# A change to a kernel

A Trainium2 kernel in raw Bass. Each change is traced through the code before it is run; then its result is given, and at the end why.

## The inputs

From the reference program:

~~~python
D_MODEL = 1024
BATCH = 1
SEQ = 1024
DEPTH = 1
POOL_WINDOWS = (2, 4, 8, 16)
POOL_GROUPS = len(POOL_WINDOWS)
POOL_WIDTH = D_MODEL
POOL_GROUP_DIM = POOL_WIDTH // POOL_GROUPS
SSM_EXPAND = 2
SSM_INNER = SSM_EXPAND * D_MODEL
SSM_HEAD_DIM = 64
SSM_HEADS = SSM_INNER // SSM_HEAD_DIM
SSM_GROUPS = 8
SSM_HEADS_PER_GROUP = SSM_HEADS // SSM_GROUPS
SSM_STATE = 128
SSM_CONV = 4
SSM_CHUNK = 128
SSM_CONV_DIM = SSM_INNER + 2 * SSM_GROUPS * SSM_STATE
SSM_NORM_GROUP = SSM_INNER // SSM_GROUPS
N_BRANCHES = 2
SPLITS = (
    POOL_WIDTH,
    POOL_WIDTH + SSM_INNER,
    POOL_WIDTH + SSM_INNER + SSM_CONV_DIM,
    POOL_WIDTH + SSM_INNER + SSM_CONV_DIM + SSM_HEADS,
    POOL_WIDTH + SSM_INNER + SSM_CONV_DIM + SSM_HEADS + D_MODEL,
)
IN_COLS = POOL_WIDTH + SSM_INNER + SSM_CONV_DIM + SSM_HEADS + N_BRANCHES * D_MODEL
PEER_HEADS = 8
PEER_KEYS = 128
PEER_EXPERTS = PEER_KEYS * PEER_KEYS
PEER_QUERY = 256
PEER_HALF = PEER_QUERY // 2
PEER_TOPK = 16
def setup_inputs(seed: int = 0) -> dict:
    key = jax.random.key(seed)
    ks = jax.random.split(key, 20)
    f32 = jnp.float32
    nrm = lambda k, shape, scale: jax.random.normal(k, shape, f32) * scale
    dt0 = jnp.exp(jax.random.uniform(ks[6], (DEPTH, SSM_HEADS), f32)
                  * (math.log(0.1) - math.log(0.001)) + math.log(0.001))
    return {
        "x": nrm(ks[0], (BATCH, SEQ, D_MODEL), 1.0),
        "w_in": nrm(ks[1], (DEPTH, D_MODEL, IN_COLS), D_MODEL ** -0.5),
        "pool_w": nrm(ks[2], (DEPTH, POOL_GROUPS, POOL_GROUP_DIM, POOL_GROUP_DIM), POOL_GROUP_DIM ** -0.5),
        "pool_scale": 1.0 + nrm(ks[3], (DEPTH, POOL_WIDTH), 0.02),
        "conv_w": nrm(ks[4], (DEPTH, SSM_CONV, SSM_CONV_DIM), SSM_CONV ** -0.5),
        "conv_b": nrm(ks[5], (DEPTH, SSM_CONV_DIM), 0.02),
        "dt_bias": dt0 + jnp.log(-jnp.expm1(-dt0)),
        "a_log": jnp.log(jax.random.uniform(ks[7], (DEPTH, SSM_HEADS), f32, 1.0, 16.0)),
        "d_skip": 1.0 + nrm(ks[8], (DEPTH, SSM_HEADS), 0.02),
        "ssm_norm_w": 1.0 + nrm(ks[9], (DEPTH, SSM_INNER), 0.02),
        "ssm_out": nrm(ks[10], (DEPTH, SSM_INNER, D_MODEL), SSM_INNER ** -0.5),
        "w_out": nrm(ks[11], (DEPTH, D_MODEL, D_MODEL), D_MODEL ** -0.5 * DN_BETA),
        "ln1_g": 1.0 + nrm(ks[12], (DEPTH, D_MODEL), 0.02),
        "ln1_b": nrm(ks[13], (DEPTH, D_MODEL), 0.02),
        "w_q": nrm(ks[14], (DEPTH, D_MODEL, PEER_HEADS * PEER_QUERY), D_MODEL ** -0.5),
        "sub_keys": nrm(ks[15], (DEPTH, 2, PEER_KEYS, PEER_HALF), PEER_HALF ** -0.5),
        "expert_u": nrm(ks[16], (DEPTH, PEER_EXPERTS, D_MODEL), D_MODEL ** -0.5),
        "expert_v": nrm(ks[17], (DEPTH, PEER_EXPERTS, D_MODEL), DN_BETA),
        "ln2_g": 1.0 + nrm(ks[18], (DEPTH, D_MODEL), 0.02),
        "ln2_b": nrm(ks[19], (DEPTH, D_MODEL), 0.02),
    }
def setup_inputs(seed=0):
    import zlib
    import numpy as np
    out = dict(_drawn_inputs(seed))
    spreads = {}
    factors = {'pool_scale': 3.237, 'd_skip': 3.517, 'ssm_norm_w': 2.791, 'ln2_g': 2.907, 'ln2_b': 2.842}
    for name, (base, spread) in spreads.items():
        noise = np.random.default_rng([zlib.crc32(name.encode()), seed]).standard_normal(out[name].shape)
        drawn = base * np.exp(spread * noise) if base else spread * noise
        out[name] = __import__('jax').numpy.asarray(drawn.astype(out[name].dtype))
    for name, factor in factors.items():
        out[name] = (out[name] * factor).astype(out[name].dtype)
    return out
~~~

## The kernel

This version passes the check below. Parts that the changes do not touch are left out, as marked.

~~~python
from contextlib import ExitStack
import concourse.bass as bass
from concourse import mybir
ALU = mybir.AluOpType
ACT = mybir.ActivationFunctionType
AX = mybir.AxisListType
F32 = mybir.dt.float32
U32 = mybir.dt.uint32
BF16 = mybir.dt.bfloat16
ds = bass.ds
P = 128
SEQ = 1024
D = 1024
KD = D // P
T = 256
NT = T // P
CHUNK = (1, 1, 2, 2, 2)
# ... lines 18 to 22 left out
INNER = 2 * D
HEADS = 32
HD = 64
GROUPS = 8
HG = HEADS // GROUPS
GW = HG * HD
TAPS = 4
PH = 8
KEYS = 128
TOPK = 16
# ... lines 33 to 39 left out
NEG = -1e30
LOWEST = -3.4028234663852886e38
RING = 4
AJ = 4
BA, BC, BW, BD = 8 * AJ, 12, 4, 8
BLOCKS = BA + BC + BW + BD
MA, MC, MW, MD = 12, 8, 4, 8
TA, TW, TD = 12, 4, 8
# ... lines 48 to 102 left out
MAIN_AT = ordinals(made_main, AJ * MA + MC + MW + MD)
TURN_AT = ordinals(made_turn, AJ * TA + TW + TD)
# ... lines 105 to 150 left out
def build(nc, x, xt, wblocks, wdt, poolw, pscale, convw, convb, dtb, alog, dskip, normw,
          ln1g, ln1b, ln2g, ln2b, subkt, eu, ev, euv, out):
    with ExitStack() as ctx:
        def sb(name, shape, dt=F32):
            return ctx.enter_context(nc.sbuf_tensor(name, shape, dt))
        def pb(name):
            return ctx.enter_context(nc.psum_tensor(name, [P, 512], F32))
        def sem(name):
            return ctx.enter_context(nc.semaphore(name))
        main = pb("main0"), pb("main1")
        turn = pb("turn0"), pb("turn1")
        ybank = pb("ybank")
        stbank = pb("stbank")
# ... lines 164 to 167 left out
        wdt_s = sb("wdt_s", [P, KD, HEADS])
        subk = sb("subk", [P, 2, KEYS])
        lng2, lnb2 = sb("lng2", [P, D]), sb("lnb2", [P, D])
        cw = sb("cw", [P, AJ * 4 * 2, TAPS])
        cbias = sb("cbias", [P, AJ * 4 * 2])
        psc = sb("psc", [P, KD])
        nw = sb("nw", [P, INNER // P])
        dtb_s, a_s = sb("dtb_s", [P, HEADS]), sb("a_s", [P, HEADS])
        dsk = sb("dsk", [P, INNER // P])
# ... lines 177 to 185 stand in the diff
        craw = craw_ln1[:, :].rearrange("p (b a t) -> p b a t", b=2, a=2)
        lng1 = craw_ln1[:, 0:D]
        cdiag = sb("cdiag", [P, 2, TAPS, P])
        cbs = cdiag[:, 0, :, :]
        lnb1 = cdiag[:, :, :, :].rearrange("p a k l -> p (a k l)")
        ctail = sb("ctail", [P, AJ * 4 * 2, 3])
        early = sb("early", [P, 2 * KD * P])
        xs = early[:, 0:4 * T].rearrange("p (c t) -> p c t", c=4)
        xtok = early[:, 4 * T:4 * T + NT * 512].rearrange("p (t c) -> p t c", t=NT)
        hT = early[:, :].rearrange("p (k t) -> p k t", k=KD)
        BT, CT = sb("BT", [P, 2, T]), sb("CT", [P, 2, T])
        btok = sb("btok", [P, NT, 256])
        zy = sb("zy", [P, 2 * NT * 512])
        zs = zy[:, 0:NT * 512].rearrange("p (t c) -> p t c", t=NT)
        yg = zy[:, NT * 512:].rearrange("p (t c) -> p t c", t=NT)
        xres = zy[:, :].rearrange("p (t c) -> p t c", t=NT)
        ptail = sb("ptail", [P, KD, HALO])
        merged = sb("merged", [P, KD, T])
        state = sb("state", [P, INNER])
        lexp = sb("lexp", [P, 2, HG, P])
        gps, asb = (lexp[:, b, :, :].rearrange("p h l -> p (h l)").rearrange("p (a t) -> p a t", a=2) for b in range(2))
        pooled = asb
        mm = sb("mm", [P, 2, HG, P])
        praw = mm[:, :, :, :].rearrange("p b h l -> p (b h l)")[:, 0:2 * (HALO + T)].rearrange("p (a t) -> p a t", a=2)
        scr = sb("scr", [P, 4 * (HALO + T)])
        psa, psb = (scr[:, a * 2 * (HALO + T):(a + 1) * 2 * (HALO + T)].rearrange("p (a t) -> p a t", a=2) for a in range(2))
        xd, xdd = (scr[:, a * 2 * GW:(a + 1) * 2 * GW].rearrange("p (b n) -> p b n", b=2) for a in range(2))
        yt1, yt2 = sb("yt1", [P, GW]), sb("yt2", [P, GW])
        NTH = NT * HEADS
# ... lines 215 to 221 stand in the diff
        late = sb("late", [P, INNER // P * T])
        yT = late[:, :].rearrange("p (k t) -> p k t", k=INNER // P)
        qT = late[:, 0:1024].rearrange("p (b s t) -> p b s t", b=2, s=2)
        ssb = late[:, 1024:2048].rearrange("p (b r n) -> p b r n", b=2, r=4)
        picked = late[:, 2048:2048 + TOPK * NCAND]
        snext = late[:, 3608:3608 + 2 * KEYS].rearrange("p (s n) -> p s n", s=2)
        bm = late[:, 2976:2976 + 128].rearrange("p (u k) -> p u k", u=8)
# ... lines 229 to 233 left out
        mflat = merged[:, :, :].rearrange("p k t -> p (k t)")
# ... lines 235 to 241 left out
        hb = [sb(f"hb{b}", [P, NT, D]) for b in range(2)]
        stats, mv = sb("stats", [P, NT, 2, 6]), sb("mv", [P, NT, 2])
        lstd = sb("lstd", [P, NT])
        lrst = sb("lrst", [P, NT])
# ... lines 246 to 251 left out
        both += [late[:, 0:2 * D], late[:, 2 * D:4 * D], early[:, :], merged[:, :, :].rearrange("p k t -> p (k t)"), zy[:, :],
# ... lines 253 to 259 left out
        const_dma = sem("const_dma")
        const_made = sem("const_made")
        dve_ready = sem("dve_ready")
        a_made = sem("a_made")
        w_ready = [sem(f"w_ready{r}") for r in range(RING)]
        block_done = sem("block_done")
        xt_ready = sem("xt_ready")
        pw_ready = sem("pw_ready")
        xres_ready = sem("xres_ready")
        main_free = sem("main_free")
        w_made = sem("w_made")
        turn_ready = sem("turn_ready")
        turn_free = sem("turn_free")
        conv_raw = sem("conv_raw")
        conv_first, conv_sum, conv_out = sem("conv_first"), sem("conv_sum"), sem("conv_out")
# ... lines 275 to 281 stand in the diff
        ddiag_ready, gated = sem("ddiag_ready"), sem("gated")
        rms_sqrt, rms_rstd = sem("rms_sqrt"), sem("rms_rstd")
        yn_ready = sem("yn_ready")
        pair_merged = sem("pair_merged")
        ln1_var, ln1_std, h_ready = sem("ln1_var"), sem("ln1_std"), sem("h_ready")
        topk_done = sem("topk_done")
        sm_in, sm_exp = sem("sm_in"), sem("sm_exp")
        idx_ready = sem("idx_ready")
        row_ready = [sem(f"row_ready{r}") for r in range(ROWS)]
        both_ready = [sem(f"both_ready{r}") for r in range(BOTHS)]
        dot_done = sem("dot_done")
        row_free, row_free_pe = sem("row_free"), sem("row_free_pe")
        hact_ready, vdiag_ready, vsum_read = sem("hact_ready"), sem("vdiag_ready"), sem("vsum_read")
        gelu_ready = sem("gelu_ready")
        ln2_var, ln2_std, out_ready, out_done = (sem(n) for n in ("ln2_var", "ln2_std", "out_ready", "out_done"))
        BANKS = 2
        TURNED = 10
        STATE = 1
        NCONST = 10
        def spread(ap, n):
            s = list(ap.shape)
            return ap.unsqueeze(len(s)).to_broadcast(s + [n])
        def heads(table, t, j, gg):
            return table[:, ds(t * HEADS + j * 2 * HG + gg * HG, HG)]
# ... lines 306 to 315 left out
        def turns(c, m):
            return TURN_AT[c + m // len(TURN_AT[0])][m % len(TURN_AT[0])]
        def scans(c, j, s):
            return 2 * AJ * FIRST[c] + 2 * CHUNK[c] * j + s
        def emptied(eng, c, m):
            eng.wait_ge(main_free, mains(c, m) + BANKS)
        def unturned(eng, c, m):
            eng.wait_ge(turn_free, turns(c, m) + BANKS)
        def conv_tile(n):
            return (xs[:, 0:2, :], xs[:, 2:4, :], BT, CT)[n]
# ... lines 326 to 343 left out
        def _(sp):
            def load_blocks(c, b):
                for r in range(RING):
                    sp.wait_ge(block_done, c * BLOCKS + b + r + 1)
                    sp.dma_start(ring[r][:, :, :], wblocks[ds(b + r, 1), :, :].rearrange("o p (k n) -> (o p) k n", k=KD)
# ... lines 349 to 351 left out
            def load_constants():
                for dst_, src in ((wdt_s[:, :, :], wdt), (dtb_s[:, :], dtb.to_broadcast([P, HEADS])),
                                  (a_s[:, :], alog.to_broadcast([P, HEADS])), (cw[:, :, :], convw),
                                  (cbias[:, :], convb), (psc[:, :], pscale), (nw[:, :], normw),
                                  (dsk[:, :], dskip), (subk[:, :, :], subkt),
                                  (lng2[:, :], ln2g.to_broadcast([P, D]))):
                    sp.dma_start(dst_, src).then_inc(const_dma, 16)
            def load_xt(c):
                sp.dma_start(xT[:, :, 0:CHUNK[c] * P], xt[:, :, ds(FIRST[c] * P, CHUNK[c] * P)]).then_inc(xt_ready, 16)
            def superchunk(c):
                for j in range(AJ):
                    load_blocks(c, j * 8)
                    if j:
                        sp.wait_ge(turn_ready, turns(c, (j - 1) * TA + 3) + TURNED)
                    elif c:
                        sp.wait_ge(turn_ready, turns(c - 1, 3 * TA + 3) + TURNED)
                    sp.dma_start(pw[:, :, :], poolw[ds(j, 1), :, :, :].rearrange("o p k n -> (o p) k n")
# ... lines 369 to 372 left out
                sp.wait_ge(turn_ready, turns(c, AJ * TA) + TURNED)
                sp.dma_start(xres[:, 0:CHUNK[c], :], x[ds(FIRST[c] * P, CHUNK[c] * P), :].rearrange("(t p) d -> p t d", p=P)).then_inc(xres_ready, 16)
                sp.dma_start(lng1, ln1g.to_broadcast([P, D])).then_inc(xres_ready, 16)
                sp.dma_start(lnb1, ln1b.to_broadcast([P, D])).then_inc(xres_ready, 16)
# ... lines 377 to 382 left out
            load_xt(0)
            for c in range(NC - 1):
                superchunk(c)
                load_xt(c + 1)
                rest(c)
            superchunk(NC - 1)
            rest(NC - 1)
# ... lines 390 to 396 stand in the diff
            pool.affine_select(out=ident[:, :], in_=ident[:, :], compare_op=ALU.not_equal, fill=1.0, base=0,
# ... lines 398 to 405 stand in the diff
                pool.iota(pfix[:, w, :], pattern=[[1, 16]], base=1, channel_multiplier=0,
                          allow_small_or_imprecise_dtypes=True).then_inc(const_made, 1)
            for n, (table, q, _, _) in enumerate(ORDER):
                (c, _, u), k = where(q), q % TOPK
                r = n % ROWS
                if table == 0 and k == 0 and u in (0, 4):
# ... lines 412 to 434 left out
        def _(pe):
            def block_in(c, turns, n):
                pe.wait_ge(w_ready[n % RING], (c * (BLOCKS // RING) + turns + n // RING + 1) * 16)
                return ring[n % RING]
            def bank(c, m, n):
                pe.wait_ge(main_free, mains(c, m + n) + 1)
                return main[mains(c, m + n) % BANKS]
            def turn_bank(c, m, n):
                pe.wait_ge(turn_free, turns(c, m + n) + 1)
                return turn[turns(c, m + n) % BANKS]
# ... lines 445 to 457 left out
            def dt_product(c):
                pe.wait_ge(xt_ready, (c + 1) * 16)
                pe.wait_ge(st_used, scans(c, 0, 0) + STATE)
                for t in range(CHUNK[c]):
                    for k in range(KD):
                        last = pe.matmul(stbank[:, 256 + t * HEADS:256 + (t + 1) * HEADS], xT[:, k, t * P:(t + 1) * P],
                                         wdt_s[:, k, :], start=(k == 0), stop=(k == KD - 1))
                last.then_inc(dt_proj, 1)
            def dt_sums(c):
                pe.wait_ge(adt_ready, c + 1)
                nth = CHUNK[c] * HEADS
# ... lines 469 to 483 stand in the diff
                pe.wait_ge(m_done, n + 3)
                pe.wait_ge(y_free, n + 1)
                if s >= 2:
# ... lines 487 to 497 stand in the diff
                                     skip_group_check=True)
                last.then_inc(y_ready, 1)
                pe.wait_ge(st_used, n + STATE)
                pe.matmul(stbank[:, 0:GW], btok[:, t, gg * P:(gg + 1) * P], xdd[:, s % 2, :],
                          start=True, stop=True).then_inc(st_ready, 1)
            def convolve(c, j, n):
                pe.wait_ge(conv_raw, (c - FILL) * 4 * AJ + j * 4 + n + 1)
                dst_ = turn_bank(c, j * TA, CONV[n])
# ... lines 506 to 510 left out
                last.then_inc(turn_ready, 1)
            def sum_row(q):
# ... lines 513 to 520 left out
                for half in range(2):
                    last = pe.matmul(vbank[half][:, :], vdiag[:, n % DIAGS, :], r[:, half * 512:(half + 1) * 512],
                                     start=first, stop=False, skip_group_check=True)
# ... lines 524 to 531 left out
            def front_a1(c, j, blocks):
                o = place(c, j * PA)
                tc = CHUNK[c] * P
                for n in blocks:
                    until(o((0, 2, 4, 6, 9, 13, 16)[n]))
                    w = block_in(c, j * (8 // RING), n)
                    dst_ = bank(c, j * MA, n)
# ... lines 539 to 541 left out
                    if n == 4:
                        pe.wait_ge(pw_ready, (c * AJ + j + 1) * 16)
                        pe.wait_ge(pool_done, c * AJ + j + 1)
                        dst_ = turn_bank(c, j * TA, 2)
# ... lines 546 to 549 left out
                        last.then_inc(turn_ready, 1)
            def front_a2(c, j):
                o = place(c, j * PA)
                nt = CHUNK[c]
                until(o(19))
                if c >= FILL:
                    unturned(pe, c, j * TA + 2)
                else:
                    pe.wait_ge(conv_out, (c * AJ + j) * 4 + 2)
                for t in range(nt):
                    dst_ = turn_bank(c, j * TA, 5 + t)
                    for ct in range(4):
                        last = pe.transpose(dst_[:, ct * P:(ct + 1) * P], xs[:, ct, t * P:(t + 1) * P], ident[:, :])
                    last.then_inc(turn_ready, 1)
                if c >= FILL:
                    unturned(pe, c, j * TA + 5)
                else:
                    pe.wait_ge(conv_out, (c * AJ + j) * 4 + 4)
                dst_ = turn_bank(c, j * TA, 7)
                for t in range(nt):
                    for ct in range(2):
                        last = pe.transpose(dst_[:, t * 256 + ct * P:t * 256 + (ct + 1) * P],
                                            BT[:, ct, t * P:(t + 1) * P], ident[:, :])
                last.then_inc(turn_ready, 1)
                for t in range(nt):
                    dst_ = turn_bank(c, j * TA, 8 + t)
                    for gg in range(2):
# ... lines 577 to 584 stand in the diff
                        scan_scores(c, j, s + 1)
                    until(o((22, 25, 28, 30)[s]))
                    scan_outputs(c, j, s)
                    if s == 0:
                        w = block_in(c, j * (8 // RING), 7)
                        tokens(c, bank(c, j * MA, 9), w, xT).then_inc(block_done, 1)
            def front_a3(c, j):
                until(step(c, (j + 1) * PA + 3))
                pe.wait_ge(yn_ready, c * AJ + j + 1)
                for gg in range(2):
                    dst_ = turn_bank(c, j * TA, 10 + gg)
                    for ct in range(2):
                        for t in range(CHUNK[c]):
                            last = pe.transpose(dst_[:, (ct * CHUNK[c] + t) * P:(ct * CHUNK[c] + t + 1) * P],
                                                yg[:, t, gg * GW + ct * P:gg * GW + (ct + 1) * P], ident[:, :])
                    last.then_inc(turn_ready, 1)
            def front_pair(c, q):
# ... lines 602 to 604 left out
                dst_ = bank(c, AJ * MA, 2 * q)
                channels(c, dst_, w, xT).then_inc(block_done, 1)
                if q == 0:
                    front_a3(c, AJ - 1)
                    unturned(pe, c, AJ * TA)
                until(o(3))
                lo, hi = block_in(c, BA // RING, 3 * q + 1), block_in(c, BA // RING, 3 * q + 2)
                dst_ = bank(c, AJ * MA, 2 * q + 1)
# ... lines 613 to 618 left out
            def front_w(c):
                o = place(c, ATW)
                pe.wait_ge(pair_merged, (c + 1) * 4)
                for t in range(CHUNK[c]):
                    for half in range(2):
                        until(o(4 * t + 2 * half))
                        dst_ = bank(c, AJ * MA + MC, 2 * t + half)
                        for n in range(2):
                            w = block_in(c, (BA + BC) // RING, 2 * half + n)
                            for k in range(KD):
                                last = pe.matmul(dst_[:, n * 256:(n + 1) * 256], merged[:, k, t * P:(t + 1) * P], w[:, k, :],
                                                 start=(k == 0), stop=(k == KD - 1))
                        last.then_inc(w_made, 1)
                    if t == CHUNK[c] - 1:
                        pe.wait_ge(w_made, 2 * FIRST[c + 1])
                        pe.sem_inc(block_done, BW)
# ... lines 635 to 638 left out
                for t in range(CHUNK[c]):
                    until(o(10 + 4 * t))
                    pe.wait_ge(h_ready, FIRST[c] + t + 1)
                    for half in range(2):
                        dst_ = turn_bank(c, AJ * TA, 2 * t + half)
                        for k in range(4):
                            last = pe.transpose(dst_[:, k * P:(k + 1) * P], h[:, t, (4 * half + k) * P:(4 * half + k + 1) * P],
                                                ident[:, :])
                        last.then_inc(turn_ready, 1)
            def front_d(c):
                def query(i, hh):
                    w = block_in(c, (BA + BC + BW) // RING + i, hh)
                    dst_ = bank(c, AJ * MA + MC + MW + i * 4, hh)
                    channels(c, dst_, w, hT).then_inc(block_done, 1)
                def score(i, hh):
                    emptied(pe, c, AJ * MA + MC + MW + i * 4 + hh + 1)
                    dst_ = turn_bank(c, AJ * TA + TW + i * 4, hh)
# ... lines 656 to 660 left out
                    last.then_inc(turn_ready, 1)
                o = place(c, ATD)
                until(o(0))
                unturned(pe, c, AJ * TA + TW)
# ... lines 665 to 701 left out
            pe.sem_inc(block_done, RING)
            pe.sem_inc(turn_ready, TURNED)
            pe.wait_ge(xt_ready, 16)
            for c in range(NC):
                for j in range(AJ):
# ... lines 707 to 709 left out
                    if c == 0 and j == 0:
                        pe.wait_ge(const_dma, 16 * NCONST)
                        pe.wait_ge(const_made, 11)
# ... lines 713 to 726 left out
        def _(act):
# ... lines 728 to 730 left out
            def turned(c, m, n):
                act.wait_ge(turn_ready, turns(c, m + n) + 1 + TURNED)
                return turn[turns(c, m + n) % BANKS]
            def silu_conv(c, j, n):
                tc = CHUNK[c] * P
                dst_ = (xs[:, 0:2, 0:tc], xs[:, 2:4, 0:tc], BT[:, :, 0:tc], CT[:, :, 0:tc])[n]
                if c < FILL:
                    act.wait_ge(conv_sum, (c * AJ + j) * 4 + n + 1)
                    for ct in range(2):
                        last = act.activation(dst_[:, ct, :], dst_[:, ct, :], ACT.Silu,
                                              bias=cbias[:, ds(j * 8 + n * 2 + ct, 1)])
# ... lines 742 to 744 left out
                for ct in range(2):
                    last = act.activation(dst_[:, ct, :], src[:, ct * tc:(ct + 1) * tc], ACT.Silu,
                                          bias=cbias[:, ds(j * 8 + n * 2 + ct, 1)])
                last.then_inc(turn_free, 1)
            def conv_weights(c, j, n):
                if c < FILL:
                    return
                for ct in range(2):
                    for k in range(TAPS):
                        last = act.activation(cdiag[:, ct, k, :], ident[:, :], ACT.Copy,
                                              scale=cw[:, ds(j * 8 + n * 2 + ct, 1), k:k + 1].rearrange("p a b -> p (a b)"))
                last.then_inc(conv_raw, 1)
            def raw_conv(c, j, n):
# ... lines 758 to 761 left out
                if c < FILL:
                    for ct in range(2):
                        last = act.activation(conv_tile(n)[:, ct, 0:tc], src[:, ct, :], ACT.Copy,
                                              scale=cw[:, ds(j * 8 + n * 2 + ct, 1), TAPS - 1:TAPS].rearrange("p a b -> p (a b)"))
                last.then_inc(main_free, 1)
# ... lines 767 to 771 left out
            def front_dt(c, part):
                nth = CHUNK[c] * HEADS
                if part == 0:
                    act.wait_ge(dt_abs, c + 1)
                    act.activation(dte[:, 0:nth], dte[:, 0:nth], ACT.Exp).then_inc(dt_exp, 1)
# ... lines 777 to 779 left out
                else:
# ... lines 781 to 783 left out
                    act.activation(cdec[:, 0:nth], stbank[:, 384:384 + nth], ACT.Exp).then_inc(dec_ready, 1)
# ... lines 785 to 792 left out
            def diagonal(q):
# ... lines 794 to 797 left out
                act.activation(vdiag[:, n % DIAGS, :], ident[:, :], ACT.Copy,
                               scale=hact[:, g % 2, q % TOPK:q % TOPK + 1]).then_inc(vdiag_ready, 1)
# ... lines 800 to 802 left out
            def tile_out(t):
                act.wait_ge(out_ready, t + 1)
                act.dma_start(out[ds(t * P, P), :], acc[t % 2][:, :]).then_inc(out_done, 16)
# ... lines 806 to 830 left out
            def front_a1(c, j):
# ... lines 832 to 834 left out
                src = filled(c, j * 8 + 1, j * MA)[:, 0:2 * tc].rearrange("p (a t) -> p a t", a=2)
                tail = ptail[:, ds(j * 2, 2), :]
                act.copy(praw[:, :, HALO:HALO + tc], src).then_inc(main_free, 1)
                act.copy(praw[:, :, 0:HALO], tail)
                act.drain()
                act.copy(tail, praw[:, :, tc:tc + HALO]).then_inc(pool_raw, 1)
                until(o(4))
                src = filled(c, j * 8 + 2, j * MA + 1)[:, 0:2 * tc].rearrange("p (a t) -> p a t", a=2)
                act.activation(gps[:, :, 0:tc], src, ACT.Sigmoid).then_inc(main_free, 1)
# ... lines 844 to 858 left out
            def silu_z(c, j, g):
                nt = CHUNK[c]
                src = filled(c, j * 8 + 7 + g, j * MA + 6 + 3 * g)[:, 0:nt * GW].rearrange("p (t n) -> p t n", t=nt)
                act.activation(zs[:, 0:nt, g * GW:(g + 1) * GW], src, ACT.Silu).then_inc(main_free, 1)
            def front_a2(c, j):
                o = place(c, j * PA)
                nt, tc = CHUNK[c], CHUNK[c] * P
# ... lines 866 to 869 left out
                src = turned(c, j * TA, 2)
                for ct in range(2):
                    last = act.activation(asb[:, ct, 0:tc], src[:, ct * tc:(ct + 1) * tc], ACT.Copy,
                                          scale=psc[:, ds(j * 2 + ct, 1)])
                last.then_inc(turn_free, 1)
# ... lines 875 to 878 left out
                for ct in range(4):
                    last = act.activation(ddiag[:, ct, :], ident[:, :], ACT.Copy, scale=dsk[:, ds(j * 4 + ct, 1)])
                last.then_inc(ddiag_ready, 1)
                until(o(18))
                silu_z(c, j, 0)
                silu_conv(c, j, 3)
                for t in range(nt):
                    act.copy(xtok[:, t, :], turned(c, j * TA, 5 + t)[:, :]).then_inc(turn_free, 1)
# ... lines 887 to 910 stand in the diff
                until(o(30))
                for s in range(steps):
                    act.wait_ge(gated, scans(c, j, s) + 1)
                    act.activation(yT[:, j * 4 + s, 0:GW], yg[:, s // 2, (s % 2) * GW:(s % 2 + 1) * GW], ACT.Square,
                                   accum_out=rms[:, s:s + 1])
                act.drain()
                act.activation(rms[:, 0:steps], rms[:, 0:steps], ACT.Sqrt, bias=eps[:, :], scale=1.0 / GW
                               ).then_inc(rms_sqrt, 1)
                act.wait_ge(rms_rstd, c * AJ + j + 1)
                for s in range(steps):
                    y = yg[:, s // 2, (s % 2) * GW:(s % 2 + 1) * GW]
                    last = act.activation(y, y, ACT.Copy, scale=rmsr[:, s:s + 1])
                last.then_inc(yn_ready, 1)
            def turned_y(c, j):
                tc = CHUNK[c] * P
                for gg in range(2):
                    src = turned(c, j * TA, 10 + gg)
                    for ct in range(2):
                        k = j * 4 + gg * 2 + ct
                        last = act.activation(yT[:, ds(k, 1), 0:tc], src[:, ct * tc:(ct + 1) * tc].unsqueeze(1), ACT.Copy,
                                              scale=nw[:, ds(k, 1)])
                    last.then_inc(turn_free, 1)
            def front_pair(c, q):
# ... lines 934 to 938 left out
                flat = lexp[:, q % 2, :, :].rearrange("p a b -> p (a b)")[:, 0:n]
                act.activation(flat, filled(c, BA + 3 * q + 1, AJ * MA + 2 * q)[:, 0:n], ACT.Sigmoid).then_inc(main_free, 1)
# ... lines 941 to 944 left out
                act.copy(flat, filled(c, BA + 3 * q + 3, AJ * MA + 2 * q + 1)[:, 0:n]).then_inc(main_free, 1)
            def front_w(c):
# ... lines 947 to 949 left out
                for t in range(CHUNK[c]):
                    for half in range(2):
                        until(o(3 + 4 * t + half))
                        act.wait_ge(w_made, 2 * (FIRST[c] + t) + half + 1)
                        src = main[mains(c, AJ * MA + MC + 2 * t + half) % BANKS]
                        act.copy(hb[c % 2][:, t, half * 512:(half + 1) * 512], src[:, :]).then_inc(main_free, 1)
# ... lines 956 to 958 left out
                for t in range(CHUNK[c]):
                    until(o((12, 15)[t]))
                    for half in range(2):
                        src = turned(c, AJ * TA, 2 * t + half)[:, :].rearrange("p (k l) -> p k l", k=4)
                        act.copy(hT[:, 4 * half:4 * half + 4, t * P:(t + 1) * P], src).then_inc(turn_free, 1)
            def front_d(c):
                def query(i, hh):
                    tc = CHUNK[c] * P
                    src = filled(c, BA + BC + BW + i * 4 + hh + 1, AJ * MA + MC + MW + i * 4 + hh
                                 )[:, 0:2 * tc].rearrange("p (a t) -> p a t", a=2)
                    act.copy(qT[:, hh % 2, :, 0:tc], src).then_inc(main_free, 1)
                def score(i, hh):
                    n = 2 * CHUNK[c]
                    src = turned(c, AJ * TA + TW + i * 4, hh)[:, 0:n * KEYS].rearrange("p (a n) -> p a n", a=n)
                    act.wait_ge(topk_done, c * PH + i * 4 + hh + 1)
                    act.copy(ssb[:, hh % 2, 0:n, :], src).then_inc(turn_free, 1)
                def exps(i):
                    act.wait_ge(sm_in, c * 2 + i + 1)
                    all_ = bex[:, 0:4 * CHUNK[c], :]
                    act.activation(all_, all_, ACT.Exp).then_inc(sm_exp, 1)
# ... lines 979 to 1020 left out
            act.dma_start(lnb2[:, :], ln2b.to_broadcast([P, D])).then_inc(out_done, 16)
            act.sem_inc(main_free, BANKS)
            act.sem_inc(turn_free, BANKS)
            act.wait_ge(const_dma, 16 * NCONST)
            act.activation(a_s[:, :], a_s[:, :], ACT.Exp).then_inc(a_made, 1)
# ... lines 1026 to 1038 left out
        def _(dve):
            def front_dt(c):
                nt = CHUNK[c]
                nth = nt * HEADS
                v, e, u, l, dt, ad, na, de = (a[:, 0:nth] for a in (dtv, dte, dtu, dtl, dt_, adt, nacum, dst))
                dve.wait_ge(dt_proj, c + 1)
                dve.tensor_tensor(v.rearrange("p (t h) -> p t h", t=nt),
                                  stbank[:, 256:256 + nth].rearrange("p (t h) -> p t h", t=nt),
                                  dtb_s[:, :].unsqueeze(1).to_broadcast([P, nt, HEADS]), ALU.add)
                dve.drain()
                dve.tensor_scalar(u, v, -1.0, None, ALU.mult)
# ... lines 1050 to 1060 left out
                dve.tensor_tensor(e, e, ad, ALU.mult)
# ... lines 1062 to 1068 left out
                dve.tensor_tensor(ad.rearrange("p (t h) -> p t h", t=nt), dt.rearrange("p (t h) -> p t h", t=nt),
                                  a_s[:, :].unsqueeze(1).to_broadcast([P, nt, HEADS]), ALU.mult).then_inc(adt_ready, 1)
                yield
                dve.wait_ge(acum_ready, c + 1)
                dve.tensor_scalar(na, stbank[:, 320:320 + nth], -1.0, None, ALU.mult)
                dve.drain()
                dve.tensor_tensor(de, stbank[:, 384:384 + nth], na, ALU.add).then_inc(dec_in, 1)
                yield
                dve.wait_ge(dec_ready, c + 1)
                dve.tensor_tensor(de, de, dt, ALU.mult)
                dve.drain()
            def pooling(c, j, first):
# ... lines 1081 to 1092 left out
                if first:
                    start = 16
                    fixed = yt1[:, 0:32].rearrange("p (a t) -> p a t", a=2)
                    dve.tensor_tensor(fixed, dst_[:, :, HALO:HALO + 16],
                                      pfix[:, j, :].unsqueeze(1).to_broadcast([P, 2, 16]), ALU.mult)
                    dve.drain()
                    dve.scalar_tensor_tensor(out=pooled[:, :, 0:16], in0=fixed, scalar=1.0 / WINDOWS[j],
                                             in1=praw[:, :, HALO:HALO + 16], op0=ALU.mult, op1=ALU.subtract)
                dve.scalar_tensor_tensor(out=pooled[:, :, start:tc], in0=dst_[:, :, HALO + start:E], scalar=1.0 / WINDOWS[j],
                                         in1=praw[:, :, HALO + start:E], op0=ALU.mult, op1=ALU.subtract
# ... lines 1103 to 1105 left out
            def convolution(c, j, n):
                tc = CHUNK[c] * P
                dst_ = (xs[:, 0:2, 0:tc], xs[:, 2:4, 0:tc], BT[:, :, 0:tc], CT[:, :, 0:tc])[n]
                dve.wait_ge(conv_first, (c * AJ + j) * 4 + n + 1)
                for k in range(TAPS - 1):
                    for ct in range(2):
                        w = cw[:, ds(j * 8 + n * 2 + ct, 1), k:k + 1].rearrange("p a b -> p (a b)")
                        last = dve.scalar_tensor_tensor(out=dst_[:, ct, :], in0=craw[:, n % 2, ct, k:k + tc], scalar=w,
                                                        in1=dst_[:, ct, :], op0=ALU.mult, op1=ALU.add)
                    if k < TAPS - 2:
                        dve.drain()
                last.then_inc(conv_sum, 1)
                yield
# ... lines 1119 to 1128 stand in the diff
                n = scans(c, j, s)
                xv = xtok[:, t, gg * GW:(gg + 1) * GW].rearrange("p (h d) -> p h d", h=HG)
                dve.tensor_tensor(xd[:, s % 2, :].rearrange("p (h d) -> p h d", h=HG), xv,
                                  spread(heads(dt_, t, j, gg), HD), ALU.mult)
                dve.tensor_tensor(xdd[:, s % 2, :].rearrange("p (h d) -> p h d", h=HG), xv,
                                  spread(heads(dst, t, j, gg), HD), ALU.mult)
                yield
                emptied(dve, c, j * MA + DECAYS[s] + 1)
                dve.tensor_tensor(mm[:, s % 2, :, :], lexp[:, s % 2, :, :],
                                  cbs[:, s, :].unsqueeze(1).to_broadcast([P, HG, P]), ALU.mult).then_inc(m_done, 1)
                yield
            def scan_post(c, j, s):
                t, gg = s // 2, s % 2
                n = scans(c, j, s)
# ... lines 1143 to 1149 stand in the diff
                                  spread(heads(cdec, t, j, gg), HD), ALU.mult)
                dve.drain()
                dve.tensor_tensor(yt1[:, :], yt1[:, :], ybank[:, 0:GW], ALU.add).then_inc(y_free, 1)
                dve.wait_ge(st_ready, n + 1)
# ... lines 1154 to 1163 stand in the diff
                yield
                dve.wait_ge(rms_sqrt, c * AJ + j + 1)
                dve.reciprocal(rmsr[:, 0:steps], rms[:, 0:steps]).then_inc(rms_rstd, 1)
# ... lines 1167 to 1172 stand in the diff
                    if s < steps - 1:
                        yield from scan_pre(c, j, s + 1)
                    yield from scan_post(c, j, s)
                yield from rms_scale(c, j)
            def front_pair(c, q):
                tc = CHUNK[c] * P
                g, m = (a[:, q % 2, :, :].rearrange("p a b -> p (a b)")[:, 0:2 * tc].rearrange("p (a t) -> p a t", a=2)
                        for a in (lexp, mm))
                dst_ = merged[:, 2 * q:2 * q + 2, 0:tc]
                emptied(dve, c, AJ * MA + 2 * q + 2)
                dve.tensor_tensor(m, m, g, ALU.mult)
# ... lines 1184 to 1186 left out
            def front_w(c):
                for t in range(CHUNK[c]):
                    emptied(dve, c, AJ * MA + MC + 2 * t + 2)
# ... lines 1190 to 1192 left out
                    dve.scalar_tensor_tensor(out=h, in0=xres[:, t, :], scalar=ALPHA, in1=h, op0=ALU.mult, op1=ALU.add)
# ... lines 1194 to 1205 left out
                    dve.scalar_tensor_tensor(out=h, in0=h, scalar=mv[:, t, 0:1], in1=lng1, op0=ALU.subtract, op1=ALU.mult)
                    dve.drain()
                    yield
                    dve.scalar_tensor_tensor(out=h, in0=h, scalar=lrst[:, t:t + 1], in1=lnb1, op0=ALU.mult, op1=ALU.add
# ... lines 1210 to 1213 left out
            def side_topk(c, i, hh):
                nt = CHUNK[c]
                unturned(dve, c, AJ * TA + TW + i * 4 + hh + 1)
                dve.memset(bsum, 0.0)
                for t in range(nt):
                    u = hh * nt + t
# ... lines 1220 to 1235 left out
            def candidates(c):
# ... lines 1237 to 1240 left out
                dve.tensor_scalar(tf[:, 0:n_u, 0, :], tf[:, 0:n_u, 0, :], float(KEYS), None, ALU.mult)
# ... lines 1242 to 1244 left out
                for along, fixed, lo, n in CANDIDATES:
                    other = src[:, :, :, 1 - along, fixed:fixed + 1].to_broadcast([P, 2, n_u, n])
# ... lines 1247 to 1284 left out
            def choose(c, i):
                nt = CHUNK[c]
# ... lines 1287 to 1319 left out
            def weights(q, n):
# ... lines 1321 to 1324 left out
                dve.tensor_tensor(hact[:, b:b + 1, k:k + n], hgel[:, b:b + 1, k:k + n],
                                  gate[c % 2][:, ds(u, 1), k:k + n], ALU.mult).then_inc(hact_ready, 1)
            summed = weighed = 0
            def sum_row(q):
# ... lines 1329 to 1338 left out
                dve.scalar_tensor_tensor(out=a, in0=r, scalar=hact[:, g % 2, k:k + 1],
                                         in1=a, op0=ALU.mult, op1=ALU.add).then_inc(row_free, 1)
                summed = number(1, q)
            def start_tile(t):
# ... lines 1343 to 1345 left out
                dve.tensor_scalar(acc[t % 2][:, :], h, ALPHA, None, ALU.mult)
                dve.drain()
            def finish_tile(t):
# ... lines 1349 to 1369 left out
                dve.scalar_tensor_tensor(out=a, in0=a, scalar=pmv[:, 0:1], in1=lng2[:, :], op0=ALU.subtract, op1=ALU.mult)
                yield
                dve.drain()
                dve.scalar_tensor_tensor(out=a, in0=a, scalar=prst[:, :], in1=lnb2[:, :], op0=ALU.mult, op1=ALU.add
# ... lines 1374 to 1416 left out
            dve.sem_inc(m_done, 2)
            dve.sem_inc(y_free, 1)
            dve.sem_inc(st_used, STATE)
            dve.sem_inc(topk_done, 2)
            dve.memset(eps[:, :], EPS)
            dve.memset(ctail[:, :, :], 0.0)
            dve.memset(ptail[:, :, :], 0.0)
# ... lines 1424 to 1431 stand in the diff
            dve.reciprocal(pfix[:, :, :], pfix[:, :, :])
            dve.drain()
            for w in range(4):
                dve.tensor_scalar(pfix[:, w, :], pfix[:, w, :], float(WINDOWS[w]), None, ALU.mult)
            dve.wait_ge(const_dma, 16 * NCONST)
            dve.wait_ge(a_made, 1)
            dve.tensor_scalar(a_s[:, :], a_s[:, :], -1.0, None, ALU.mult).then_inc(dve_ready, 1)
# ... lines 1439 to 1476 left out
def kernel(**inputs):
# ... lines 1478 to 1482 left out
    at = {"pool": 0, "z": D, "x": D + INNER, "B": D + 2 * INNER, "C": D + 2 * INNER + D,
          "dt": 2 * D + INNER * 2 + D, "gp": 2 * D + INNER * 2 + D + HEADS, "gs": 3 * D + INNER * 2 + D + HEADS}
# ... lines 1485 to 1504 left out
    arrays = {
# ... lines 1506 to 1508 left out
        "wdt": w_in[:, at["dt"]:at["dt"] + HEADS].reshape(KD, P, HEADS).transpose(1, 0, 2),
# ... lines 1510 to 1528 left out
~~~

## The check

Each version is built for the chip and then run in the instruction-level simulator with its race detector on. The run must end, and the outputs must be finite and agree with the reference within bounds. A version can fail by a data race, a semaphore race, a deadlock, NaN or inf, wrong values, a read of memory that it has not written, or a refusal by the build. The simulator fills memory that was never written with NaN and refuses most reads of bytes that still belong to an earlier tile. The race detector takes semaphore waits and drains, with what follows from them, as order. Queue order serves between TensorE's matmuls and transposes, except in the row-tile case below; on another engine it does not order a compute instruction's write after an earlier compute instruction's read, whatever the distance. It also counts as data races, when nothing orders them, two engines on one PSUM bank and 32-partition quadrant, reads included; two matmuls from different row tiles of one tiling mode into one bank and quadrant; and two Pool instructions in which different Q7 cores both read or both write the same 16 partitions, the cores being counted from each operand's start partition. A wait on an engine's compute instruction covers its earlier compute instructions. Most reads of SBUF or PSUM bytes last written under another tensor's name are refused, padding included.

## Change 1, to the kernel above

~~~diff
--- before.py
+++ after.py
@@ -177,9 +177,7 @@
         ddiag = sb("ddiag", [P, 4, P])
         eps = sb("eps", [P, 1])
         ident, upper, ones = sb("ident", [P, P]), sb("upper", [P, P]), sb("ones", [P, P])
-        mask = sb("mask", [P, P])
-        ident_short, mask_short = sb("ident_short", [P, P], BF16), sb("mask_short", [P, P], BF16)
-        mask4 = mask_short[:, :].unsqueeze(1).to_broadcast([P, HG, P])
+        below = sb("below", [P, P])
         iota = sb("iota", [P, NCAND])
         pfix = sb("pfix", [P, 4, 16])
         craw_ln1 = sb("craw_ln1", [P, 2 * 2 * (3 + T)])
@@ -215,7 +213,6 @@
         dtv, dte, dtu, dtl = (yt2[:, a * NTH:(a + 1) * NTH] for a in range(4))
         dt_ = sb("dt_", [P, NTH])
         adt = sb("adt", [P, NTH])
-        adtc = sb("adtc", [P, NT, 2 * HG])
         nacum, eacum, dst, cdec = (sb(n, [P, NTH]) for n in ("nacum", "eacum", "dst", "cdec"))
         rms = sb("rms", [P, 4])
         rmsr = sb("rmsr", [P, 4])
@@ -275,7 +272,7 @@
         pool_raw, pool_done = sem("pool_raw"), sem("pool_done")
         dt_proj, dt_abs, dt_exp, dt_u, dt_ln = (sem(n) for n in ("dt_proj", "dt_abs", "dt_exp", "dt_u", "dt_ln"))
         adt_ready, acum_ready, dec_in, dec_ready = (sem(n) for n in ("adt_ready", "acum_ready", "dec_in", "dec_ready"))
-        adtc_ready = sem("adtc_ready")
+        gates_read, steps_made = sem("gates_read"), sem("steps_made")
         l_ready = sem("l_ready")
         m_done = sem("m_done")
         y_ready, y_free, st_ready, st_used = sem("y_ready"), sem("y_free"), sem("st_ready"), sem("st_used")
@@ -390,7 +387,7 @@
         @block.gpsimd
         def _(pool):
             pool.memset(ones[:, :], 1.0).then_inc(const_made, 1)
-            pool.memset(mask[:, :], 0.0).then_inc(const_made, 1)
+            pool.memset(below[:, :], 1.0).then_inc(const_made, 1)
             pool.wait_ge(const_dma, 16 * NCONST)
             pool.memset(ident[:, :], 0.0).then_inc(const_made, 1)
             pool.wait_ge(const_made, 3)
@@ -398,8 +395,8 @@
                                pattern=[[1, P]], channel_multiplier=-1).then_inc(const_made, 1)
             pool.affine_select(out=upper[:, :], in_=ones[:, :], compare_op=ALU.is_ge, fill=0.0, base=0,
                                pattern=[[1, P]], channel_multiplier=-1).then_inc(const_made, 1)
-            pool.affine_select(out=mask[:, :], in_=mask[:, :], compare_op=ALU.is_ge, fill=NEG, base=0,
-                               pattern=[[1, P]], channel_multiplier=-1).then_inc(const_made, 1)
+            pool.affine_select(out=below[:, :], in_=below[:, :], compare_op=ALU.is_gt, fill=0.0, base=0,
+                               pattern=[[-1, P]], channel_multiplier=1).then_inc(const_made, 1)
             pool.iota(iota[:, :], pattern=[[1, NCAND]], base=0, channel_multiplier=0,
                       allow_small_or_imprecise_dtypes=True).then_inc(const_made, 1)
             for w in range(4):
@@ -469,15 +466,10 @@
                 pe.matmul(stbank[:, 320:320 + nth], upper[:, :], adt[:, 0:nth], start=True, stop=True)
                 pe.matmul(stbank[:, 384:384 + nth], ones[:, :], adt[:, 0:nth], start=True, stop=True).then_inc(acum_ready, 1)
             def scan_scores(c, j, s):
-                t, gg = s // 2, s % 2
                 lbank = bank(c, j * MA, DECAYS[s])
-                pe.matmul(lbank[:, :], ident_short[:, :], mask4, start=True, stop=False,
-                          skip_group_check=True)
-                for h in range(HG):
-                    last = pe.matmul(lbank[:, h * P:(h + 1) * P],
-                                     adtc[:, t, gg * HG + h:gg * HG + h + 1].to_broadcast([P, P]), upper[:, :],
-                                     start=False, stop=(h == HG - 1), skip_group_check=True)
-                last.then_inc(l_ready, 1)
+                pe.wait_ge(steps_made, scans(c, j, s) + 1)
+                pe.matmul(lbank[:, :], below[:, :], lexp[:, s % 2, :, :].rearrange("p h l -> p (h l)"),
+                          start=True, stop=True).then_inc(l_ready, 1)
             def scan_outputs(c, j, s):
                 t, gg = s // 2, s % 2
                 n = scans(c, j, s)
@@ -487,11 +479,13 @@
                     pe.wait_ge(st_used, n - 1 + STATE)
                 if s == 0:
                     pe.wait_ge(ddiag_ready, c * AJ + j + 1)
-                pe.matmul(ybank[:, GW:2 * GW], CT[:, gg, t * P:(t + 1) * P],
-                          state[:, ds(j * 2 * GW + gg * GW, GW)], start=True, stop=False, skip_group_check=True)
+                begun = n >= 2 * AJ
+                if begun:
+                    pe.matmul(ybank[:, GW:2 * GW], CT[:, gg, t * P:(t + 1) * P],
+                              state[:, ds(j * 2 * GW + gg * GW, GW)], start=True, stop=False, skip_group_check=True)
                 for ct in range(2):
                     pe.matmul(ybank[:, ct * P:(ct + 1) * P], xs[:, 2 * gg + ct, t * P:(t + 1) * P],
-                              ddiag[:, 2 * gg + ct, :], start=False, stop=False, skip_group_check=True)
+                              ddiag[:, 2 * gg + ct, :], start=not begun and ct == 0, stop=False, skip_group_check=True)
                 for h in range(HG):
                     last = pe.matmul(ybank[:, h * HD:(h + 1) * HD], mm[:, s % 2, h, :],
                                      xd[:, s % 2, h * HD:(h + 1) * HD], start=False, stop=(h == HG - 1),
@@ -577,8 +571,6 @@
                         last = pe.matmul(dst_[:, gg * P:(gg + 1) * P], BT[:, gg, t * P:(t + 1) * P],
                                          CT[:, gg, t * P:(t + 1) * P], start=True, stop=True)
                     last.then_inc(turn_ready, 1)
-                pe.wait_ge(adtc_ready, c * AJ + j + 1)
-                unturned(pe, c, j * TA + 8)
                 scan_scores(c, j, 0)
                 for s in range(2 * nt):
                     if s < 2 * nt - 1:
@@ -887,24 +879,29 @@
                 act.copy(btok[:, 0:nt, :], turned(c, j * TA, 7)[:, 0:nt * 256].rearrange("p (t n) -> p t n", t=nt)
                          ).then_inc(turn_free, 1)
                 until(o(20))
-                for t in range(nt):
-                    act.copy(cbs[:, 2 * t:2 * t + 2, :],
-                             turned(c, j * TA, 8 + t)[:, 0:2 * P].rearrange("p (g l) -> p g l", g=2)).then_inc(turn_free, 1)
+            def log_steps(c, j, s):
+                n = scans(c, j, s)
+                act.wait_ge(gates_read, c * AJ + j + 1)
+                act.wait_ge(m_done, n + 1)
+                t, gg = s // 2, s % 2
+                for h in range(HG):
+                    last = act.activation(lexp[:, s % 2, h, :], upper[:, :], ACT.Copy,
+                                          scale=adt[:, ds(t * HEADS + j * 2 * HG + gg * HG + h, 1)])
+                last.then_inc(steps_made, 1)
             def decays(c, j, s):
                 n = scans(c, j, s)
                 act.wait_ge(l_ready, n + 1)
-                act.wait_ge(m_done, n + 1)
-                t, gg = s // 2, s % 2
                 lbank = main[mains(c, j * MA + DECAYS[s]) % BANKS]
-                for h in range(HG):
-                    last = act.activation(lexp[:, s % 2, h, :], lbank[:, h * P:(h + 1) * P], ACT.Exp,
-                                          bias=nacum[:, ds(t * HEADS + j * 2 * HG + gg * HG + h, 1)])
-                last.then_inc(main_free, 1)
+                act.activation(lexp[:, s % 2, :, :].rearrange("p h l -> p (h l)"), lbank[:, :], ACT.Exp).then_inc(main_free, 1)
             def front_a3(c, j):
                 o = place(c, j * PA)
                 steps = 2 * CHUNK[c]
+                for s in range(2):
+                    log_steps(c, j, s)
                 for s in range(steps):
                     until(o((20, 21, 23, 26)[s]))
+                    if s >= 2:
+                        log_steps(c, j, s)
                     decays(c, j, s)
                     if s == 1:
                         silu_z(c, j, 1)
@@ -1119,10 +1116,8 @@
             def merge_pool(c, j):
                 unturned(dve, c, j * TA + 3)
                 tc = CHUNK[c] * P
-                dve.tensor_tensor(merged[:, ds(j * 2, 2), 0:tc], asb[:, :, 0:tc], gps[:, :, 0:tc], ALU.mult)
-                for t in range(CHUNK[c]):
-                    last = dve.tensor_copy(adtc[:, t, :], adt[:, ds(t * HEADS + j * 2 * HG, 2 * HG)])
-                last.then_inc(adtc_ready, 1)
+                dve.tensor_tensor(merged[:, ds(j * 2, 2), 0:tc], asb[:, :, 0:tc], gps[:, :, 0:tc], ALU.mult
+                                  ).then_inc(gates_read, 1)
                 yield
             def scan_pre(c, j, s):
                 t, gg = s // 2, s % 2
@@ -1143,7 +1138,19 @@
                 y3 = yt1[:, :].rearrange("p (h d) -> p h d", h=HG)
                 dve.drain()
                 st = state[:, ds(j * 2 * GW + gg * GW, GW)]
+                y = yg[:, t, gg * GW:(gg + 1) * GW]
+                z = zs[:, t, gg * GW:(gg + 1) * GW]
                 dve.wait_ge(y_ready, n + 1)
+                if n < 2 * AJ:
+                    if s == 1:
+                        emptied(dve, c, j * MA + 10)
+                    dve.tensor_tensor(y, ybank[:, 0:GW], z, ALU.mult).then_inc(gated, 1)
+                    dve.wait_ge(st_ready, n + 1)
+                    dve.tensor_copy(st, stbank[:, 0:GW]).then_inc(st_used, 1)
+                    dve.wait_ge(gated, n + 1)
+                    dve.sem_inc(y_free, 1)
+                    yield
+                    return
                 dve.tensor_tensor(y3, ybank[:, GW:2 * GW].rearrange("p (h d) -> p h d", h=HG),
                                   spread(heads(eacum, t, j, gg), HD), ALU.mult)
                 dve.tensor_tensor(st.rearrange("p (h d) -> p h d", h=HG), st.rearrange("p (h d) -> p h d", h=HG),
@@ -1154,10 +1161,9 @@
                 dve.tensor_tensor(st, st, stbank[:, 0:GW], ALU.add).then_inc(st_used, 1)
                 yield
                 dve.drain()
-                y = yg[:, t, gg * GW:(gg + 1) * GW]
                 if s == 1:
                     emptied(dve, c, j * MA + 10)
-                dve.tensor_tensor(y, yt1[:, :], zs[:, t, gg * GW:(gg + 1) * GW], ALU.mult).then_inc(gated, 1)
+                dve.tensor_tensor(y, yt1[:, :], z, ALU.mult).then_inc(gated, 1)
                 yield
             def rms_scale(c, j):
                 steps = 2 * CHUNK[c]
@@ -1167,6 +1173,12 @@
                 yield
             def scan(c, j):
                 unturned(dve, c, j * TA + 8)
+                for t in range(CHUNK[c]):
+                    dve.wait_ge(turn_ready, turns(c, j * TA + 8 + t) + 1 + TURNED)
+                    dve.tensor_tensor(cbs[:, 2 * t:2 * t + 2, :],
+                                      turn[turns(c, j * TA + 8 + t) % BANKS][:, 0:2 * P].rearrange("p (g l) -> p g l", g=2),
+                                      upper[:, :].unsqueeze(1).to_broadcast([P, 2, P]), ALU.mult).then_inc(turn_free, 1)
+                dve.drain()
                 yield from scan_pre(c, j, 0)
                 steps = 2 * CHUNK[c]
                 for s in range(steps):
@@ -1424,8 +1436,6 @@
             dve.memset(state[:, :], 0.0)
             dve.drain()
             dve.wait_ge(const_made, 11)
-            dve.tensor_copy(ident_short[:, :], ident[:, :])
-            dve.tensor_copy(mask_short[:, :], mask[:, :])
             for w in range(4):
                 dve.tensor_scalar(pfix[:, w, :], pfix[:, w, :], float(WINDOWS[w]), None, ALU.min)
             dve.drain()
~~~

### Trace

1. Hunks in order.
 - Tensors: `mask`, `ident_short`, `mask_short`, `mask4` and `adtc` go; `below` [128,128] fp32 comes.
 - Semaphores: `adtc_ready` is replaced by `gates_read` and `steps_made`.
 - Pool: `below` is memset to 1.0, then `affine_select` with `is_gt`.
 - PE `scan_scores`: one fp32 matmul of `below` by `lexp[:, s % 2]` into the whole `lbank`.
 - PE `scan_outputs`: no state product for n < 8; the first `ddiag` product starts the bank.
 - PE `front_a2`: the waits on `adtc_ready` and on turn tile 8 go.
 - ACT: the `cbs` copy goes; `log_steps` is added; `decays` is one Exp in place of four.
 - DVE: `merge_pool` increments `gates_read`; `scan_post` gets a short path; `scan` builds masked `cbs` and increments `turn_free`; two startup copies go.

2. Constants. `const_made` still gets 3 memsets, 4 selects/iota and 4 `pfix` iotas, 11 in all, matching `dve.wait_ge(const_made, 11)`. The in-place select on `below` follows `pool.wait_ge(const_made, 3)`. `is_gt` stands in the field where `is_ge` stood. Space falls: 512 B for `mask` is exchanged for 512 B for `below`, and the rest is freed.

3. Is the decay still right? `upper[p,l]` is 1 for l >= p. `below[p,m]` keeps 1 where p - m > 0. `log_steps` writes `lexp[p,h,l] = upper[p,l] * adt[p,h]`. The product at (m,l) sums adt over m < p <= l, which is acum[l] - acum[m] for l >= m, and 0 for l < m. Exp turns the latter into 1, and the new `cbs * upper` zeroes it. For m = l the exponent is 0, as before. The adt column `t*HEADS + j*8 + gg*4 + h` selects the same head as the old `adtc`. Exponents are never positive, so no inf arises.

4. Operands. The moving operand is 512 fp32 wide and `lbank` is one 2 KiB bank; both operands are fp32 in SBUF. The DVE multiply reads one input from PSUM (`turn`) and one from SBUF, which the Trainium skill's PSUM page allows. The ACT scale is a [128,1] fp32 column.

5. Does `log_steps` overwrite something live in `lexp`? `gps` is half 0 and `asb` half 1. Their last reader is `merge_pool`, whose multiply now carries `gates_read`; ACT waits for `c * AJ + j + 1`. For reuse within a scan, `m_done` starts at 2, so scan k finishing gives k+3. `log_steps` at n waits n+1, hence scan n-2's multiply is complete. Example: n=10 (c=2 has base 16, so take c=1, j=1, s=0) waits 11, which is scan 8. At s=2, half 0 is rewritten only after scan base+0 was multiplied. PE reads after `steps_made` n+1, and the Exp overwrites only after `l_ready` n+1. Both directions are closed.

6. Source `adt` and `upper` on ACT. `upper` is ordered through `gates_read`, issued by DVE after its `const_made` wait. Could DVE rewrite `adt` for c+1 while ACT still reads it? `front_dt(c+1)` waits `dt_proj`, PE's `dt_product` waits `st_used` for all earlier scans, and each scan's `m_done` chain passes through `steps_made`, `l_ready` and `main_free`. That settles it.

7. The removed PE waits. `unturned(pe, c, j*TA+8)` ordered PE after ACT's `xtok` and `btok` copies. `btok` is read in `scan_outputs` behind `m_done` n+3, and DVE's first multiply is behind its own `unturned(dve, c, j * TA + 8)`. The first score product needs only `lexp`, `below` and a bank obtained with the `main_free` wait.

8. `turn_free` now has two incrementing engines. DVE waits until tiles through 7 are freed, then waits `turn_ready` for tile 8 and increments, then tile 9 (absent for one-tile chunks). ACT's next increment is tile 10 in `turned_y`; tile 10 is filled after `yn_ready`, which follows ACT's waits on `gated`, which DVE issues after both increments. So increments come in tile order, and PE's wait for tile 11 cannot be met by a stranger. The two turn banks alternate; tile 10's bank wait covers tile 8's read.

9. `cbs` aliases `cdiag[:, 0]` and `lnb1`. DVE's write follows `turn_ready` of tile 8, so PE's convolve reads precede it, and through `conv_raw` so do ACT's writes. The next ACT `cdiag` write follows ACT's `gated` waits, past the last `cbs` read. The `lnb1` DMA waits for the last j's tile 11, also past `gated`. A DVE write after DVE's own earlier read of `cbs` has `dve.drain()` from `scan_post` between. The new drain covers the write before `scan_pre` reads it.

10. Short path. c=0 has one tile, so n = 2j+s = 0..7, each head group's first chunk, with zero state. n=8 is c=1, j=0, s=0, the first with state. In PSUM, ct=0 with start clears the whole bank's bits; ct=1 finds clear bits and overwrites columns 128:256; the four head products then add. Columns 256:512 are not read for n < 8. Stale bits cannot enter.

11. Short path on DVE. `y` equals ybank times `z`. For s=0, `silu_z(c, j, 0)` precedes ACT's tile 7 free. For s=1, `emptied(dve, c, j * MA + 10)` covers tile 9. The old `yg` bytes were transposed by PE before this scan's outputs in PE's order, and `y_ready` covers that. `tensor_copy(st, stbank)` equals 0 times decay plus the bank. The memset of `state` is separated by drains, and `dt_product(1)` waits for `st_used` 9 before PE reads it.

12. `dve.sem_inc(y_free, 1)` is a sequencer act and would not itself signal completion. It stands behind `dve.wait_ge(gated, n + 1)`, and `gated` is attached to the very multiply reading `ybank`. At n=0 that gives `y_free` 2, what PE wants for n=1. At n=7 it is 9, what n=8 wants. The returned generator continues normally.

13. Deadlock. PE: scores 0, scores 1, outputs 0, z tile 9, scores 2. ACT: steps 0, steps 1, decays 0, decays 1, z tile 9, steps 2, decays 2. Steps 2 wants scan 0's multiply, which needs only decays 0. Steps 3 wants scan 1's. DVE runs pre 0, pre 1, post 0, pre 2. No cycle in the printed parts.

14. One new coupling remains. PE's scores 0 now sits behind ACT's `until(o(20))` while PE has passed only 19; scores 2 sits behind ACT's 23 while PE has passed 22, and scores 3 behind 26 with PE at 25. If ACT's side work in that one step needed PE side work of the same step, the queues would lock. The side schedule and DIAGS are left out, so this cannot be decided; the printed direction is ACT's `vdiag_ready` feeding PE, with a ring of `DIAGS` slots as slack.

15. Other uses of the removed names in hidden lines cannot be seen; all printed uses are removed together.

16. Weighing: arithmetic, aliasing and semaphore order close. The riskiest new access is ACT's write of `lexp` over `gps`/`asb` and earlier decays, closed by `act.wait_ge(gates_read, c * AJ + j + 1)` and `act.wait_ge(m_done, n + 1)`. The residual risk is the one-step coupling of step 14, a deadlock if anything. The forecast is a pass.

Verdict before the run: it passes the check (chance of passing: 79 in 100).

### Result

The version passed the check. It also gave the right result on a Trainium2 chip.

## Why change 1 passed

A near version failed with a semaphore race:

~~~text
SemaphoreRace: PE (I-10642) waits for semaphore $115 turn_free >= 74, which can be met by Activation (I-18031) (incremented it to 74) and also by DVE (I-23133) (incremented it to 75): on hardware the wait may pass after either.
~~~

From that version to this one:

~~~diff
--- before.py
+++ after.py
@@ -1173,4 +1173,5 @@
                 yield
             def scan(c, j):
+                unturned(dve, c, j * TA + 8)
                 for t in range(CHUNK[c]):
                     dve.wait_ge(turn_ready, turns(c, j * TA + 8 + t) + 1 + TURNED)
~~~

The tightest place is `turn_free`. ACT's `cbs` copies, which freed turn tiles 8 and 9, are gone, and DVE now frees those tiles in `scan`, while ACT still frees tile 7 with the `btok` copy. Two engines thus add to one counter that PE reads as a count of tiles freed in order.

PE's own bank wait for tile 8 guarantees only that the tile two ordinals earlier was freed, so `turn_ready` for tile 8 does not tell DVE that ACT's tile 7 copy has finished. `unturned(dve, c, j * TA + 8)` does: it waits for `turns + BANKS`, which is every earlier tile, before DVE's first increment.

The near version lacks exactly that line. Its message has ACT raising `turn_free` to 74 and DVE to 75, with PE waiting for 74. Likely these are the tile 7 and tile 8 frees, and PE's wait is for the tile two ordinals after tile 7. PE could then refill the bank ACT was still copying (not run on a chip).

The rule, from the message, is that different unordered increments must not be able to meet one wait. The line also stands in the earlier kernel; there ACT made the printed frees of tiles 7 and 8 in its own order. On the way back, ACT's tile 10 free follows `gated`, which DVE raises after its frees.

The trace in hindsight. Step 8 decided it: it saw two engines incrementing `turn_free` and closed both directions, DVE after tile 7 through `unturned` and ACT's tile 10 after `gated`. Its last clause, "tile 10's bank wait covers tile 8's read", is too wide. It holds for two-tile chunks. If, as step 8 itself takes it, tile 9 is absent in a one-tile chunk, tile 10 reuses tile 7's bank and tile 11's wait covers tile 8. Its conclusion stands.

Step 16 named the `lexp` overwrite as the riskiest access; the near run points to `turn_free` order. The counts in steps 2, 5 and 12 recompute as stated: 11, n-2, and 2 and 9.

Step 14 left a possible deadlock open because the side schedule is left out; the pass settles it for this build. Step 11's order of the `yg` transposes also rested on left-out calls, and step 15 on unseen uses.

To carry over. When the freeing of some tiles moves to a second engine on a shared counting semaphore, check at each handover that the new engine's first increment comes after the old engine's last, or after each wait that counts that last one and not the new one, and the reverse. Where the filler's own bank wait is all it knows of the frees, as for tile 8, a ready signal under two-bank buffering proves only the frees up to the tile two ordinals back.
